# A change to a kernel

A Trainium2 kernel in Tile. Each change is traced through the code before it is run; then its result is given, and at the end why.

## The inputs

From the reference program:

~~~python
D_MODEL = 1024
BATCH = 1
SEQ = 512
DEPTH = 2
N_META = 16
CHUNK = 64
PAD = CHUNK - N_META
D_FF = 2816
EPS = 1e-6
N_MIXERS = 2
N_RET = (DEPTH + 1) // 2
N_GLA = DEPTH // 2
RET_HEADS = 4
RET_DK = D_MODEL // RET_HEADS
RET_DV = 2 * D_MODEL // RET_HEADS
RET_IN = 2 * D_MODEL + 4 * D_MODEL
ROPE_BASE = 10000.0
GLA_HEADS = 4
GLA_DK = D_MODEL // 2 // GLA_HEADS
GLA_DV = D_MODEL // GLA_HEADS
GLA_RANK = 16
GLA_TAU = 16.0
GLA_HK = GLA_HEADS * GLA_DK
GLA_HV = GLA_HEADS * GLA_DV
GLA_IN = 2 * GLA_HK + 2 * GLA_HV + GLA_RANK
kernel_name = "hybrid_retnet_gla_macaron_meta"
_drawn_inputs = setup_inputs
def setup_inputs(seed: int = 0) -> dict:
    key = jax.random.key(seed)
    ks = jax.random.split(key, 20)
    nrm = lambda k, shape, fan_in: jax.random.normal(k, shape, jnp.float32) * (fan_in ** -0.5)
    gain = lambda k, shape: 1.0 + 0.01 * jax.random.normal(k, shape, jnp.float32)
    return {
        "x": jax.random.normal(ks[0], (BATCH, SEQ, D_MODEL), jnp.float32),
        "meta_tokens": jax.random.normal(ks[1], (N_META, D_MODEL), jnp.float32),
        "norm_ffn1": gain(ks[2], (DEPTH, D_MODEL)),
        "ffn1_w_in": nrm(ks[3], (DEPTH, D_MODEL, 2 * D_FF), D_MODEL),
        "ffn1_w_out": nrm(ks[4], (DEPTH, D_FF, D_MODEL), D_FF),
        "norm_mix": gain(ks[5], (DEPTH, D_MODEL)),
        "norm_ffn2": gain(ks[6], (DEPTH, D_MODEL)),
        "ffn2_w_in": nrm(ks[7], (DEPTH, D_MODEL, 2 * D_FF), D_MODEL),
        "ffn2_w_out": nrm(ks[8], (DEPTH, D_FF, D_MODEL), D_FF),
        "ret_w_in": nrm(ks[9], (N_RET, D_MODEL, RET_IN), D_MODEL),
        "ret_head_norm": gain(ks[10], (N_RET, RET_HEADS, RET_DV)),
        "ret_w_out": nrm(ks[11], (N_RET, RET_HEADS * RET_DV, D_MODEL), RET_HEADS * RET_DV),
        "gla_w_in": nrm(ks[12], (N_GLA, D_MODEL, GLA_IN), D_MODEL),
        "gla_w_gate": nrm(ks[13], (N_GLA, GLA_RANK, GLA_HK), GLA_RANK),
        "gla_b_gate": 0.1 * jax.random.normal(ks[14], (N_GLA, GLA_HK), jnp.float32),
        "gla_head_norm": gain(ks[15], (N_GLA, GLA_HEADS, GLA_DV)),
        "gla_w_out": nrm(ks[16], (N_GLA, GLA_HV, D_MODEL), GLA_HV),
        "final_norm": gain(ks[17], (D_MODEL,)),
    }
def setup_inputs(seed=0):
    import zlib
    import numpy as np
    out = dict(_drawn_inputs(seed))
    spreads = {}
    factors = {'norm_ffn1': 6.463,
     'norm_mix': 3.266,
     'norm_ffn2': 26.076,
     'ret_head_norm': 31.301,
     'gla_b_gate': 3.061,
     'gla_head_norm': 64.0,
     'final_norm': 32.907}
    for name, (base, spread) in spreads.items():
        noise = np.random.default_rng([zlib.crc32(name.encode()), seed]).standard_normal(out[name].shape)
        drawn = base * np.exp(spread * noise) if base else spread * noise
        out[name] = __import__('jax').numpy.asarray(drawn.astype(out[name].dtype))
    for name, factor in factors.items():
        out[name] = (out[name] * factor).astype(out[name].dtype)
    return out
~~~

## The kernel

This version passes the check below. Parts that the changes do not touch are left out, as marked.

~~~python
import collections
from contextlib import ExitStack
import numpy as np
import concourse.bass as bass
import concourse.tile as tile
from concourse import mybir
from concourse._compat import with_exitstack
F32 = mybir.dt.float32
F32R = mybir.dt.float32r
I32 = mybir.dt.int32
AF = mybir.ActivationFunctionType
ALU = mybir.AluOpType
P = 128
D = 1024
KD = D // P
NM = 16
T = 528
EPS = 1e-6
NF = 22
GROUPS = ((0, 4), (4, 6), (6, 10), (10, 14), (14, 18), (18, 22))
HALVES = ((0, 264), (264, 528))
GHALVES = ((0, 272), (272, 528))
XHALVES = ((16, 272), (272, 528))
RH, RDV = 4, 512
JT = 112
JW = (112, 112, 112, 112, 80)
CUT = 112
BY_JT = ((0, 112, 4, 448), (448, 80, 1, 80))
BY_P = ((16, 128, 4, 512), (0, 128, 1, 16))
CW = 1024
PW = 512
AHEAD = 5
G_F1, G_MIX, G_F2, G_FIN, G_RH, G_GH, G_BG = 0, 16, 32, 48, 56, 72, 80
NG = 84
class Weights:
    UNIT = ("a11", "s2", "s1", "s3", "a12", "s4", "a22")
    def __init__(self, tc, ctx, raw_bufs=4, bufs=7):
        self.nc = tc.nc
        self.raw_pool = ctx.enter_context(tc.tile_pool(name="wraw", bufs=raw_bufs))
        self.pool = ctx.enter_context(tc.tile_pool(name="wsplit", bufs=bufs))
        self.raw_bufs, self.bufs = raw_bufs, bufs
        self.chunks, self.raw = [], {}
        self.plan, self.parts, self.sums = [], {}, {}
        self.loaded = self.done = self.split = self.taken = 0
        self.live = set()
        self.sum_pool = None
    def add(self, key, ap):
        n = ap.shape[1]
        c = len(self.chunks)
        self.chunks.append(ap)
        for o in range(0, n, PW):
            self.plan.append((key, c, o, min(PW, n - o), o + PW >= n))
    def add_unit(self, key, ap1, ap2, between):
        c = len(self.chunks)
        self.chunks += [ap1, ap2]
        for q in self.UNIT:
            if q == "s3":
                between()
            self.plan.append((key + (q,), c, q, PW, {"s4": c, "a22": c + 1}.get(q)))
    def _load(self):
        while self.loaded < min(self.done + self.raw_bufs, len(self.chunks)):
            ap = self.chunks[self.loaded]
            t = self.raw_pool.tile([P, CW], F32, tag="raw", name=f"raw{self.loaded}")
            self.nc.sync.dma_start(t[:, :ap.shape[1]], ap)
            self.raw[self.loaded] = t
            self.loaded += 1
    def _piece(self, c, q):
        V = self.nc.vector
# ... lines 69 to 73 left out
        if (c, q) not in self.sums:
# ... lines 75 to 77 left out
            t = self.sum_pool.tile([P, PW], F32, tag="wsum", name=f"w{q}_{c}")
# ... lines 79 to 81 left out
    def _split(self, upto):
        oldest = min(self.live, default=self.taken)
        upto = min(upto, len(self.plan), oldest + self.bufs)
        while self.split < upto:
# ... lines 86 to 89 left out
            hi = self.pool.tile([P, PW], F32R, tag="hi", name=f"whi{i}")
            lo = self.pool.tile([P, PW], F32R, tag="lo", name=f"wlo{i}")
# ... lines 92 to 99 left out
    def prime(self, n=None):
        bufs = self.raw_bufs
        self.raw_bufs = n or bufs
        self._load()
        self.raw_bufs = bufs
    def get(self, key):
        i = self.taken
        assert self.plan[i][0] == key, (self.plan[i][0], key)
        n = 1
        while len(key) == len(self.plan[i][0]) and i + n < len(self.plan) and self.plan[i + n][0] == key:
            n += 1
        self.taken += n
        self.live.update(range(i, i + n))
        self._split(i + n)
        return [(j,) + self.parts.pop(j) for j in range(i, i + n)]
    @staticmethod
    def at(w, c):
        _, hi, lo = w[c // PW]
        c %= PW
        return hi[:, c:c + P], lo[:, c:c + P]
    def fetch(self, ahead=AHEAD):
        self._split(self.taken + ahead)
    def free(self, w):
        self.live.difference_update(j for j, _, _ in w)
@with_exitstack
def trunk(ctx, tc, a):
    nc = tc.nc
    V, S, G = nc.vector, nc.scalar, nc.gpsimd
    const = ctx.enter_context(tc.tile_pool(name="const", bufs=1))
    resid = ctx.enter_context(tc.tile_pool(name="resid", bufs=1))
    upool = ctx.enter_context(tc.tile_pool(name="upool", bufs=1))
    tmp = ctx.enter_context(tc.tile_pool(name="tmp", bufs=2))
    acc = ctx.enter_context(tc.tile_pool(name="acc", bufs=4, space=bass.MemoryType.PSUM))
    W = Weights(tc, ctx)
    def plan_ffn(w_in, w_out, layer, which):
        def out(gi, ds):
            f0, f1 = GROUPS[gi]
            for d in ds:
                W.add((which, layer, "o", gi, d), w_out[layer, d, :, f0 * P:f1 * P])
        for gi, (f0, f1) in enumerate(GROUPS):
            if gi == 0:
                for f in range(f0, f1):
                    W.add((which, layer, "g", f), w_in[layer, f])
                    W.add((which, layer, "u", f), w_in[layer, NF + f])
                continue
            ds = list(range(KD))
            per = KD // (f1 - f0)
            for f in range(f0, f1, 2):
                for s, o in (("g", 0), ("u", NF)):
                    mine, ds = ds[:per], ds[per:]
                    W.add_unit((which, layer, s, f), w_in[layer, o + f], w_in[layer, o + f + 1],
                               lambda: out(gi - 1, mine[:per // 2]))
                    out(gi - 1, mine[per // 2:])
        out(len(GROUPS) - 1, range(KD))
    def plan_ro(h):
        for dp in range(4):
            W.add(("ro", h, dp), a["ret_o"][h, dp])
# ... lines 157 to 195 left out
    xa = resid.tile([P, KD, T], F32, name="xa")
    x = [xa[:, d, :] for d in range(KD)]
    xT = a["xT"].rearrange("(d p) t -> p d t", p=P)
    gains = const.tile([P, NG], F32, name="gains")
# ... lines 200 to 205 left out
    ident = const.tile([P, P], F32, name="ident")
    nc.sync.dma_start(ident, a["tri"][0])
    causal = const.tile([P, P], F32, name="causal")
    nc.sync.dma_start(causal, a["tri"][1])
    ones = const.tile([P, P], F32, name="ones")
    V.memset(ones, 1.0)
    half_neg = const.tile([P, 8], F32, name="half_neg")
    V.memset(half_neg, -0.5)
    uh = [upool.tile([P, T], F32R, tag=f"uh{d}", name=f"uh{d}") for d in range(KD)]
    ul = [upool.tile([P, T], F32R, tag=f"ul{d}", name=f"ul{d}") for d in range(KD)]
    rb = upool.tile([P, T], F32, tag="rb", name="rb")
    rc = upool.tile([P, 8], F32, tag="rc", name="rc")
    pend = collections.deque()
    def later(n, fn):
        pend.append([n, fn])
    def hook():
        W.fetch()
        if pend:
            pend[0][0] -= 1
            if pend[0][0] <= 0:
                pend.popleft()[1]()
    def drain_pending():
        while pend:
            pend.popleft()[1]()
    def mm3(ps, lh, ll, rh, rl, start, stop, **kw):
        nc.tensor.matmul(ps, lhsT=lh, rhs=rh, start=start, stop=False, **kw)
        nc.tensor.matmul(ps, lhsT=lh, rhs=rl, start=False, stop=False, **kw)
        nc.tensor.matmul(ps, lhsT=ll, rhs=rh, start=False, stop=stop, **kw)
    def acc_tile(name):
        return acc.tile([P, 2, 512], F32, tag="acc", name=name)
    def proj(ps_out, w, off, nk, xh, xl, rng):
        for k in range(nk):
            mm3(ps_out, *W.at(w, off + k * P),
                xh[k][:, rng[0]:rng[1]], xl[k][:, rng[0]:rng[1]], k == 0, k == nk - 1)
    def split(hi, lo, src):
        S.copy(hi, src)
        V.tensor_sub(lo, src, hi.bitcast(F32))
    def rsqrt_rows(sq, n, width, name, finish):
        w = 88 if n == 264 else 128
        nj = n // w
        st = acc_tile(f"st_{name}")[:, 0, :]
        for j in range(nj):
            nc.tensor.matmul(st[:w, j:j + 1], lhsT=sq[:, j * w:(j + 1) * w], rhs=ones[:, 0:1],
                             start=(j == 0), stop=(j == nj - 1), skip_group_check=True)
        ms = tmp.tile([P, 4], F32, tag="ms", name=f"ms_{name}")
        V.tensor_scalar(ms[:w, :nj], st[:w, :nj], 1.0 / width, EPS, ALU.mult, ALU.add)
        r = tmp.tile([P, 4], F32, tag="r", name=f"r_{name}")
        G.tensor_tensor(r[:w, :nj], ms[:w, :nj], half_neg[:w, :nj], ALU.pow)
        dg = tmp.tile([P, 512], F32, tag="dg", name=f"dg_{name}", bufs=1)
        V.tensor_tensor(dg[:w, :n].rearrange("p (j t) -> p j t", j=nj),
                        ident[:w, :w].unsqueeze(1).broadcast_to([w, nj, w]),
                        r[:w, :nj].unsqueeze(2).broadcast_to([w, nj, w]), ALU.mult)
        def spread():
            bc = acc_tile(f"bc_{name}")[:, 0, :]
            nc.tensor.matmul(bc[:, :n], lhsT=ones[:w, :], rhs=dg[:w, :n], start=True, stop=True)
            finish(bc)
        return spread
    count = [0]
    def enter(gcol, by):
        count[0] += 1
        name = f"n{count[0]}"
        t0 = min(b[0] for b in by)
        sq = tmp.tile([P, T], F32, tag="sqa", name=f"sqa_{name}", bufs=1)
        def scaled(d):
            g = gains[:, gcol + d:gcol + d + 1]
            split_scaled(uh[d][:, t0:], ul[d][:, t0:], x[d][:, t0:], g)
        def squared(d):
            if d == 0:
                S.activation(sq[:, t0:], x[0][:, t0:], AF.Square)
            else:
                t = tmp.tile([P, T], F32, tag="sg", name=f"sq_{name}_{d}")
                S.activation(t[:, t0:], x[d][:, t0:], AF.Square)
                V.tensor_add(sq[:, t0:], sq[:, t0:], t[:, t0:])
            if d == KD - 1:
                later(1, stats)
        def feed(d):
            scaled(d)
            if d >= 2:
                squared(d - 2)
            if d == KD - 1:
                squared(d - 1)
                squared(d)
        def stats():
            st = acc_tile(f"st_{name}")[:, 0, :]
            col, first = 0, True
            cols = []
            for b0, w, nb, _ in by:
                for j in range(nb):
                    nc.tensor.matmul(st[:w, col + j:col + j + 1], lhsT=sq[:, b0 + j * w:b0 + (j + 1) * w],
                                     rhs=ones[:, 0:1], start=first, stop=b0 == by[-1][0] and j == nb - 1,
                                     skip_group_check=True)
                    first = False
                cols.append(col)
                col += nb
            dg = tmp.tile([P, T], F32, tag="dg", name=f"dg_{name}", bufs=1)
            for (b0, w, nb, m), c in zip(by, cols):
                ms = tmp.tile([P, 4], F32, tag="ms", name=f"ms_{name}{c}")
                V.tensor_scalar(ms[:w, :nb], st[:w, c:c + nb], 1.0 / D, EPS, ALU.mult, ALU.add)
                r = rc[:w, c:c + nb]
                G.tensor_tensor(r, ms[:w, :nb], half_neg[:w, :nb], ALU.pow)
                n = m // nb
                V.tensor_tensor(dg[:w, b0:b0 + m].rearrange("p (j t) -> p j t", j=nb),
                                ident[:w, :n].unsqueeze(1).broadcast_to([w, nb, n]),
                                r.unsqueeze(2).broadcast_to([w, nb, n]), ALU.mult)
            def spread():
                for b0, w, nb, m in by:
                    bc = acc_tile(f"bc_{name}_{b0}")[:, 0, :]
                    nc.tensor.matmul(bc[:, :m], lhsT=ones[:w, :], rhs=dg[:w, b0:b0 + m], start=True, stop=True)
                    S.copy(rb[:, b0:b0 + m], bc[:, :m])
            later(2, spread)
        feed.scaled, feed.squared, feed.gcol = scaled, squared, gcol
        return feed
    def split_scaled(hi, lo, src, by_row):
        S.activation(hi, src, AF.Copy, scale=by_row)
        V.scalar_tensor_tensor(lo, src, by_row, hi.bitcast(F32), ALU.mult, ALU.subtract)
    def pair(t, halves):
        return t[:, halves[0][0]:halves[1][1]].rearrange("p (b t) -> p b t", b=2)
    def width(halves):
        return halves[0][1] - halves[0][0]
    def ffn(which, layer, halves, gcol, feed):
        me = f"{which}{layer}"
        (a0, a1), (b0, b1) = halves
        wd = a1 - a0
        with tc.tile_pool(name=f"h_{me}", bufs=10) as hp, tc.tile_pool(name=f"t_{me}", bufs=1) as tp, \
                tc.tile_pool(name=f"s_{me}", bufs=4) as sp:
            W.sum_pool = sp
            th = [tp.tile([P, 4, 264], F32R, tag=f"th{k}", name=f"th{me}{k}") for k in range(4)]
            tl = [tp.tile([P, 4, 264], F32R, tag=f"tl{k}", name=f"tl{me}{k}") for k in range(4)]
            def hidden(f, hh, hl, up):
                hh.append(hp.tile([P, T], F32R, tag="hh", name=f"hh{me}{f}"))
                hl.append(hp.tile([P, T], F32R, tag="hl", name=f"hl{me}{f}"))
                split(hh[-1][:, a0:], hl[-1][:, a0:], up[:, a0:])
            def tiles(s, f):
                return tmp.tile([P, T], F32, tag={"g": "sg", "u": "hf"}[s], name=f"{s}{me}{f}")
            def normed(k, r0, r1):
                t = tmp.tile([P, T], F32, tag=("sqa", "dg")[k // 4], name=f"un{me}{k}_{r0}", bufs=1)
                V.scalar_tensor_tensor(t[:, r0:r1], x[k][:, r0:r1], gains[:, gcol + k:gcol + k + 1], rb[:, r0:r1],
                                       ALU.mult, ALU.mult)
                return t
            def sums(k):
                u1, u2 = normed(k, a0, b1), normed(k + 4, a0, b1)
                t = tp.tile([P, 4, 264], F32, tag="tt", name=f"tt{me}{k}")
                V.tensor_sub(t[:, 0, :wd], u1[:, b0:b1], u1[:, a0:a1])
                V.tensor_sub(t[:, 1, :wd], u2[:, b0:b1], t[:, 0, :wd])
                V.tensor_sub(t[:, 2, :wd], u2[:, b0:b1], u1[:, b0:b1])
                V.tensor_sub(t[:, 3, :wd], u2[:, a0:a1], t[:, 1, :wd])
                split(th[k][:, :, :wd], tl[k][:, :, :wd], t[:, :, :wd])
            def renorm(k, r0, r1):
                t = normed(k, r0, r1)
                split(uh[k][:, r0:r1], ul[k][:, r0:r1], t[:, r0:r1])
            def unit(s, f, first, mid, done):
                xy, zz = acc_tile(f"xy{me}{s}{f}"), acc_tile(f"z{me}{s}{f}")
                ps = {"X": xy[:, 0, :wd], "Y": xy[:, 1, :wd], "Z": zz[:, 0, :wd]}
                su = tp.tile([P, 4, 264], F32, tag="su", name=f"su{me}{s}{f}")
                s1, s5, u2, u3 = (su[:, i, :wd] for i in range(4))
                started = set()
                def quarter(q, into, what):
                    w = W.get((which, layer, s, f, q))
                    for k in range(4):
                        if what[0] == "t":
                            i = int(what[1]) - 1
                            rh, rl = th[k][:, i, :wd], tl[k][:, i, :wd]
                        else:
                            kk = k + 4 * (int(what[1]) - 1)
                            r0, r1 = halves[int(what[2]) - 1]
                            rh, rl = uh[kk][:, r0:r1], ul[kk][:, r0:r1]
                        mm3(ps[into], *W.at(w, k * P), rh, rl, k == 0 and into not in started, k == 3, skip_group_check=True)
                    started.add(into)
                    W.free(w)
                    hook()
                quarter("a11", "X", "b11")
                S.copy(s1, ps["X"])
                quarter("s2", "Y", "t2")
                V.tensor_add(u2, ps["Y"], s1)
                quarter("s1", "Z", "t1")
                S.copy(s5, ps["Z"])
                mid()
                quarter("s3", "Y", "t3")
                V.tensor_add(u3, ps["Y"], s1)
                quarter("a12", "X", "b21")
                done(0, 0, None, ps["X"])
                quarter("s4", "Z", "b22")
                done(0, 1, ps["Z"], u2)
                done(1, 1, u3, s5)
                quarter("a22", "Y", "t4")
                done(1, 0, ps["Y"], s1)
            prev = None
            for gi, (f0, f1) in enumerate(GROUPS):
                hh, hl = [], []
                for f in range(f0, f1 if gi == 0 else f0):
                    ps = {}
                    for s in "gu":
                        w = W.get((which, layer, s, f))
                        ps[s] = acc_tile(f"p{me}{s}{f}")
                        for hf, (r0, r1) in enumerate(halves):
                            proj(ps[s][:, hf, :wd], w, 0, KD, uh, ul, (r0, r1))
                            if hf == 1:
                                W.free(w)
                            hook()
                    if f == 0:
                        drain_pending()
                    sg, up = tiles("g", f), tiles("u", f)
                    V.tensor_mul(pair(sg, halves), ps["g"][:, :, :wd], pair(rb, halves))
                    S.activation(sg[:, a0:], sg[:, a0:], AF.Silu)
                    V.tensor_mul(pair(up, halves), ps["u"][:, :, :wd], pair(rb, halves))
                    V.tensor_mul(up[:, a0:], up[:, a0:], sg[:, a0:])
                    hidden(f, hh, hl, up)
                    sums(f)
                if gi == 0:
                    for k in range(KD):
                        renorm(k, a0, a1)
                    for k in range(4, KD):
                        renorm(k, b0, b1)
                todo = prev or []
                per = KD // (f1 - f0)
                for f in range(f0, f0 if gi == 0 else f1, 2):
                    sg, up = [], []
                    for s in "gu":
                        res = [tiles(s, f + i) for i in range(2)]
                        mine, todo = todo[:per], todo[per:]
                        def done(i, hf, a_, b_):
                            o = res[i][:, halves[hf][0]:halves[hf][1]]
                            if s == "g":
                                if a_ is None:
                                    S.activation(o, b_, AF.Silu)
                                else:
                                    V.tensor_add(o, a_, b_)
                                    S.activation(o, o, AF.Silu)
                            else:
                                g = sg[i][:, halves[hf][0]:halves[hf][1]]
                                if a_ is None:
                                    V.tensor_mul(o, b_, g)
                                else:
                                    V.tensor_add(o, a_, b_)
                                    V.tensor_mul(o, o, g)
                        unit(s, f, gi == 1 and f == f0 and s == "g", lambda: [st() for st in mine[:per // 2]], done)
                        for st in mine[per // 2:]:
                            st()
# ... lines 444 to 453 left out
                else:
                    out_last(key, hh, hl, halves, 0.5)
    def out_steps(name, key, hh, hl, halves, scale, feed, per=1):
        nk, wd = len(hh), width(halves)
        ws = {}
# ... lines 459 to 473 left out
    def out_proj(*args, **kw):
        for st in out_steps(*args, **kw):
            st()
    def out_last(key, hh, hl, halves, scale):
        nk, wd = len(hh), width(halves)
        tail = 4
        sqa = [upool.tile([P, T], F32, tag=f"ul{hf}", name=f"sqf{hf}") for hf in range(2)]
        ws, ps, xg = {}, {}, {}
        out_a = a["out"].rearrange("(d p) t -> p d t", p=P)
        def evac(d, hf):
            r0, r1 = halves[hf]
            V.scalar_tensor_tensor(x[d][:, r0:r1], ps[d][:, hf, :wd], scale, x[d][:, r0:r1], ALU.mult, ALU.add)
            if d == 0:
                S.activation(sqa[hf][:, :wd], x[0][:, r0:r1], AF.Square)
            else:
                t = tmp.tile([P, T], F32, tag="hf", name=f"sqf{hf}_{d}")
                S.activation(t[:, :wd], x[d][:, r0:r1], AF.Square)
                V.tensor_add(sqa[hf][:, :wd], sqa[hf][:, :wd], t[:, :wd])
            if hf == 1:
                xg[d] = upool.tile([P, wd], F32, tag=f"uh{d}", name=f"xg{d}")
                S.activation(xg[d], x[d][:, r0:r1], AF.Copy, scale=gains[:, G_FIN + d:G_FIN + d + 1])
        def first_half(bc):
            r0, r1 = halves[0]
            for q in range(4):
                y = upool.tile([P, T], F32, tag=f"ul{2 + q}", name=f"y{q}")[:, :2 * wd]
                for i in range(2):
                    d = 2 * q + i
                    V.scalar_tensor_tensor(y[:, i * wd:(i + 1) * wd], x[d][:, r0:r1], gains[:, G_FIN + d:G_FIN + d + 1], bc[:, :wd],
                                           ALU.mult, ALU.mult)
                nc.sync.dma_start(out_a[:, 2 * q:2 * q + 2, :], y.rearrange("p (b t) -> p b t", b=2))
        for d in range(KD):
            ws[d] = W.get(key(d))
            ps[d] = acc_tile(f"pl_{d}")
            for hf, (r0, r1) in enumerate(halves[:1 if d >= KD - tail else 2]):
                proj(ps[d][:, hf, :wd], ws[d], 0, nk, hh, hl, (r0, r1))
                if hf == 1:
                    W.free(ws[d])
                hook()
            for hf in range(1 if d >= KD - tail else 2):
                evac(d, hf)
        later(1, lambda: later(1, rsqrt_rows(sqa[0], wd, D, "fa", first_half)))
        for d in range(KD - tail, KD):
            ps[d] = acc_tile(f"pl2_{d}")
            r0, r1 = halves[1]
            proj(ps[d][:, 1, :wd], ws[d], 0, nk, hh, hl, (r0, r1))
            W.free(ws[d])
            hook()
            evac(d, 1)
        drain_pending()
        drain_pending()
        yt = [acc_tile(f"yt{j}") for j in range(2)]
        def turn(d):
            for j in range(2):
                nc.tensor.transpose(yt[j][:, d // 4, (d % 4) * P:(d % 4 + 1) * P], xg[d][:, j * P:(j + 1) * P], ident)
        for d in range(KD - 2):
            turn(d)
        st = acc_tile("st_fb")[:, 0, :]
        for j in range(2):
            nc.tensor.matmul(st[:, j:j + 1], lhsT=sqa[1][:, j * P:(j + 1) * P], rhs=ones[:, 0:1],
                             start=(j == 0), stop=(j == 1), skip_group_check=True)
        for d in range(KD - 2, KD):
            turn(d)
        ms = tmp.tile([P, 4], F32, tag="ms", name="ms_fb")
        V.tensor_scalar(ms[:, :2], st[:, :2], 1.0 / D, EPS, ALU.mult, ALU.add)
        r = tmp.tile([P, 4], F32, tag="r", name="r_fb")
        G.tensor_tensor(r[:, :2], ms[:, :2], half_neg[:, :2], ALU.pow)
        for b in range(2):
            for j in range(2):
                ys = (tmp.tile([P, T], F32, tag="hf", name=f"yb{j}{b}") if j else
                      upool.tile([P, T], F32, tag=f"ul{6 + b}", name=f"yb{j}{b}"))[:, :512]
                if j == 0:
                    S.activation(ys, yt[j][:, b, :], AF.Copy, scale=r[:, j:j + 1])
                else:
                    V.tensor_scalar(ys, yt[j][:, b, :], r[:, j:j + 1], None, ALU.mult)
                nc.sync.dma_start(a["out_b"][j * P:(j + 1) * P, b * 512:(b + 1) * 512], ys)
    def retention(feed):
        with tc.tile_pool(name="retp", bufs=1) as rp:
            og = {}
            def out(h, fd=None):
                out_proj(f"r{h}", lambda dp: ("ro", h, dp), og[h][0], og[h][1], HALVES, 1.0, fd, per=2)
            for h in range(RH):
                tabs, qk = {}, {}
                for i, s in enumerate("qk"):
                    tabs[s] = rp.tile([P, 2, T], F32, tag="rope" + s, name=f"rope{s}{h}")
                    nc.sync.dma_start(tabs[s], a["rope"][h, i])
                def rope(s):
                    ps = []
                    for m in range(2):
                        w = W.get(("rqk", (0 if s == "q" else 8) + 2 * h + m))
                        ps.append(acc_tile(f"p{s}{h}{m}"))
                        for hf, r in enumerate(HALVES):
                            proj(ps[m][:, hf, :264], w, 0, KD, uh, ul, r)
                            if hf == 1:
                                W.free(w)
                            hook()
                    if h == 0 and s == "q":
                        drain_pending()
                    tab = tabs[s]
                    for c in range(2):
                        V.tensor_mul(tab[:, c, :], tab[:, c, :], rb)
                    for m, (ca, cb, op) in enumerate(((0, 1, ALU.subtract), (1, 0, ALU.add))):
                        pa = tmp.tile([P, T], F32, tag="sg", name=f"ra{s}{h}{m}")
                        pb = tmp.tile([P, T], F32, tag="hf", name=f"rb{s}{h}{m}")
                        V.tensor_mul(pair(pa, HALVES), ps[0][:, :, :264], pair(tab[:, ca, :], HALVES))
                        V.tensor_mul(pair(pb, HALVES), ps[1][:, :, :264], pair(tab[:, cb, :], HALVES))
                        V.tensor_tensor(pa, pa, pb, op)
                        qk[s, m] = [rp.tile([P, T], F32R, tag=f"{s}{i}{m}", name=f"{s}{i}{m}_{h}") for i in range(2)]
# ... lines 581 to 586 left out
                for m in range(4):
                    w = W.get(("rv", h, m))
                    pv = acc_tile(f"pv{h}{m}")
                    for hf, r in enumerate(HALVES):
                        proj(pv[:, hf, :264], w, 0, KD, uh, ul, r)
                        if hf == 1:
                            W.free(w)
                        hook()
                    vt.append(rp.tile([P, T], F32, tag=f"gs{m}", name=f"vt{h}{m}"))
                    S.copy(pair(vt[m], HALVES), pv[:, :, :264])
                vh = rp.tile([P, 5, RDV], F32R, tag="vh", name=f"vh{h}")
                vl = rp.tile([P, 5, RDV], F32R, tag="vl", name=f"vl{h}")
                def turn(j):
                    j0, jw = j * JT, JW[j]
                    tv = acc_tile(f"tv{h}{j}")[:, 0, :]
                    for m in range(4):
                        nc.tensor.transpose(tv[:jw, m * P:(m + 1) * P], vt[m][:, j0:j0 + jw], ident)
                    split_scaled(vh[:jw, j, :], vl[:jw, j, :], tv[:jw, :], rc[:jw, j:j + 1])
                ph, pl, sgs = [], [], []
                def score(j):
                    j0, jw = j * JT, JW[j]
                    sc = acc_tile(f"sc{h}{j}")
                    ph.append(rp.tile([P, T - j0], F32R, tag=f"ph{j}", name=f"ph{h}{j}"))
                    pl.append(rp.tile([P, T - j0], F32R, tag=f"pl{j}", name=f"pl{h}{j}"))
                    segs = HALVES if j == 0 else ((j0, T),)
                    n = segs[0][1] - segs[0][0]
                    for b, (i0, i1) in enumerate(segs):
# ... lines 614 to 622 left out
                def gate(m):
                    w = W.get(("rg", h, m))
                    pg = acc_tile(f"pg{h}{m}")
                    sg = rp.tile([P, T], F32, tag=f"gs{m}", name=f"gs{h}{m}")
                    for hf, r in enumerate(HALVES):
                        proj(pg[:, hf, :264], w, 0, KD, uh, ul, r)
                        if hf == 1:
                            W.free(w)
                        hook()
                    V.tensor_mul(pair(sg, HALVES), pg[:, :, :264], pair(rb, HALVES))
                    S.activation(sg, sg, AF.Silu)
                    sgs.append(sg)
# ... lines 635 to 639 left out
                sqs = tmp.tile([P, T], F32, tag="sqa", name=f"osq{h}", bufs=1)
                for m in range(4):
# ... lines 642 to 654 left out
                    t = sqs if m == 0 else tmp.tile([P, T], F32, tag="sg", name=f"osq{h}{m}")
# ... lines 656 to 665 left out
                og[h] = [[rp.tile([P, T], F32R, tag=tags[i][m], name=f"og{i}{h}{m}") for m in range(4)]
                         for i in range(2)]
                def finish(q0, q1, h=h, sgs=sgs):
                    def fin(bc):
                        for m in range(4):
                            t = tmp.tile([P, T], F32, tag="hf", name=f"og{h}{m}{q0}")[:, :q1 - q0]
                            V.tensor_mul(t, sgs[m][:, q0:q1], bc[:, :q1 - q0])
                            split(og[h][0][m][:, q0:q1], og[h][1][m][:, q0:q1], t)
                    return fin
                def stats(sqs=sqs, h=h, finish=finish):
                    for q, (q0, q1) in enumerate(HALVES):
                        later(1, rsqrt_rows(sqs[:, q0:q1], q1 - q0, RDV, f"ro{h}{q}", finish(q0, q1)))
# ... lines 678 to 680 left out
                    drain_pending()
            out(RH - 1, feed)
    def gla(feed):
        with tc.tile_pool(name="glap", bufs=1) as gp:
            masks = gp.tile([P, 7, P], I32, tag="masks", name="masks")
            nc.sync.dma_start(masks, a["lmask"])
            zh = gp.tile([P, T], F32R, tag="goh00", name="zh")
            zl = gp.tile([P, T], F32R, tag="gol00", name="zl")
            A = gp.tile([P, 4, T], F32, tag="A", name="A")
            def proj_tiles(tiles, done_fn):
                for t in tiles:
                    w = W.get(t)
                    ps = acc_tile("pg_" + "_".join(map(str, t)))
                    for hf, (r0, r1) in enumerate(GHALVES):
                        proj(ps[:, hf, :r1 - r0], w, 0, KD, uh, ul, (r0, r1))
                        if hf == 1:
                            W.free(w)
                        hook()
                    done_fn(t, ps)
            def banks(ps, n=256):
                flat = ps.rearrange("p b t -> p (b t)")
                return flat[:, 16:16 + 2 * 496].rearrange("p (b t) -> p b t", b=2)[:, :, :n]
            Q, K, Km = {}, {}, {}
            def gates():
                wg = W.get(("gw",))
                ab = gp.tile([P, 4, T], F32, tag="v0", name="gab")
                for h in range(4):
                    ps = acc_tile(f"gate{h}")
                    for q, (q0, q1) in enumerate(HALVES):
                        mm3(ps[:, q, :q1 - q0], *W.at(wg, h * P),
                            zh[:, q0:q1], zl[:, q0:q1], True, True)
                    b = gains[:, G_BG + h:G_BG + h + 1]
                    S.activation(pair(ab[:, h, :], HALVES), ps[:, :, :264], AF.Abs, bias=b)
                    V.tensor_scalar(pair(A[:, h, :], HALVES), ps[:, :, :264], b, 0.0, ALU.add, ALU.min)
                S.activation(ab, ab, AF.Exp, scale=-1.0)
                S.activation(ab, ab, AF.Ln, bias=1.0)
# ... lines 717 to 721 left out
            FIRST = (0, 768, 512, 1152)
            def qk_done(t, ps):
                kind, h = t[0], t[1] if len(t) > 1 else 0
                if kind == "gz":
                    drain_pending()
                    z = tmp.tile([P, T], F32, tag="hf", name="gz")
# ... lines 728 to 733 left out
                if "Q" not in pr:
                    pr["Q"] = gp.tile([P, 2, 512], F32, tag="Q", name=f"Q{p}")
                    pr["K"] = gp.tile([P, 2, 512], F32, tag="K", name=f"K{p}")
                    pr["Km"] = gp.tile([P, 2, P], F32, tag="Km", name=f"Km{p}")
# ... lines 738 to 744 left out
            def levels(p, filler):
                pr = pairs[p]
                Qt, Kt, Km_ = pr["Q"], pr["K"], pr["Km"]
                Pd = gp.tile([P, 2, 512], F32, tag="Pd", name=f"Pd{p}")
                tot = A[:, 2 * p:2 * p + 2, NM:]
                def tile_scores(name):
                    ps = acc_tile(name)
                    for j in range(2):
                        for J in range(4):
                            nc.tensor.matmul(ps[:, j, J * P:(J + 1) * P], lhsT=Kt[:, j, J * P:(J + 1) * P],
                                             rhs=Qt[:, j, J * P:(J + 1) * P], start=(J == 0), stop=(J == 3),
                                             skip_group_check=True)
                    return ps
# ... lines 758 to 763 left out
                def advance(s, tot, keys=True):
                    nb = 512 // (2 * s)
                    new = gp.tile([P, 2, nb], F32, tag=f"tot{s}", name=f"tot{p}_{s}") if keys else None
# ... lines 767 to 791 left out
                PF = [gp.tile([P, 2, 1280], F32R, tag=f"PF{i}", name=f"PF{i}{p}") for i in range(2)]
# ... lines 793 to 808 left out
                for s in (1, 2, 4, 8):
# ... lines 810 to 814 left out
                    if s < 8:
                        new = gp.tile([P, 2, nb], F32, tag=f"mt{s}", name=f"mt{p}_{s}")
# ... lines 817 to 827 left out
                PM = [gp.tile([P, 2, 512], F32R, tag="QK"[i], name=f"PM{i}{p}") for i in range(2)]
                split(PM[0], PM[1], ps)
                pr.update(PF=PF, PM=PM)
            def values(p):
                pr = pairs[p]
                pr["v"] = [gp.tile([P, 5, 512], F32R, tag=f"v{i}", name=f"v{i}{p}") for i in range(2)]
# ... lines 834 to 836 left out
                for j in range(2):
                    for m in range(2):
                        for hf in range(2):
                            def step(j=j, m=m, hf=hf):
                                if hf == 0:
                                    hold["w"] = W.get(("gv", 2 * p + j, m))
                                    hold["ps"] = acc_tile(f"gv{p}{j}{m}")
                                proj(hold["ps"][:, hf, :264], hold["w"], 0, KD, uh, ul, HALVES[hf])
                                if hf == 1:
                                    W.free(hold["w"])
                                hook()
                                if hf == 1:
                                    if not vt:
                                        tv = gp.tile([P, 4, T], F32, tag="PF0", name=f"vt{p}")
                                        vt.update({(q // 2, q % 2): tv[:, q, :] for q in range(4)})
                                    S.copy(pair(vt[j, m], HALVES), hold["ps"][:, :, :264])
                            steps.append(step)
                def turn(jt):
                    t0, c = (0, 4) if jt == 0 else (NM + (jt - 1) * P, jt - 1)
                    tv = acc_tile(f"tv{p}{jt}")[:, 0, :]
                    for j in range(2):
                        for m in range(2):
                            nc.tensor.transpose(tv[:, (2 * j + m) * P:(2 * j + m + 1) * P], vt[j, m][:, t0:t0 + P], ident)
                    split_scaled(pr["v"][0][:, jt, :], pr["v"][1][:, jt, :], tv, rc[:, c:c + 1])
                steps.append(lambda: [turn(jt) for jt in range(5)])
                return steps
            def gate_steps(p):
                pr = pairs[p]
                pr["sg"] = {}
                steps = []
                for j in range(2):
                    for m in range(2):
                        def step(j=j, m=m):
                            w = W.get(("gg", 2 * p + j, m))
                            pg = acc_tile(f"gg{p}{j}{m}")
                            sg = gp.tile([P, 512], F32, tag=f"gsg{m}", name=f"gsg{p}{j}{m}")
                            for q, (q0, q1) in enumerate(XHALVES):
                                proj(pg[:, q, :q1 - q0], w, 0, KD, uh, ul, (q0, q1))
                                if q == 1:
                                    W.free(w)
                                hook()
                            V.tensor_mul(sg.rearrange("p (b t) -> p b t", b=2), pg[:, :, :256], pair(rb, XHALVES))
                            S.activation(sg, sg, AF.Silu)
                            pr["sg"][j, m] = sg
                        steps.append(step)
                return steps
            def pv(p, j):
                pr = pairs[p]
                h = 2 * p + j
                po = acc_tile(f"go{h}")
                vh, vl = pr["v"]
                for m in range(2):
# ... lines 889 to 895 left out
                ob = gp.tile([P, 2, 512], F32, tag="Pd", name=f"gob{h}")
                V.tensor_copy(ob, po)
                s2 = tmp.tile([P, T], F32, tag="sg", name=f"gs2{h}")
                s1 = tmp.tile([P, T], F32, tag="sqa", name=f"gs1{h}", bufs=1)
# ... lines 900 to 902 left out
                def fin(bc):
                    for m in range(2):
                        gc = gains[:, G_GH + 2 * h + m:G_GH + 2 * h + m + 1]
                        t = tmp.tile([P, 528], F32, tag="hf", name=f"gt{h}{m}")
                        V.scalar_tensor_tensor(t[:, :512], ob[:, m, :], gc, bc, ALU.mult, ALU.mult)
                        V.tensor_mul(t[:, :512], t[:, :512], pr["sg"][j, m])
                        if p == 0:
                            oh = gp.tile([P, T], F32R, tag=f"goh{j}{m}", name=f"goh{h}{m}")
                            ol = gp.tile([P, T], F32R, tag=f"gol{j}{m}", name=f"gol{h}{m}")
                        else:
                            if m == 0:
                                both = gp.tile([P, 4, T], F32R, tag=("A", "v0")[j], name=f"gohl{h}")
# ... lines 915 to 919 left out
            def run(steps):
                for st in steps:
                    st()
# ... lines 923 to 951 left out
                def filler(n=1):
                    for _ in range(n):
                        if queue:
                            queue.popleft()()
# ... lines 956 to 1007 left out
    def cols(w, n):
        m = w.shape[1] // n
        return np.ascontiguousarray(w.reshape(KD, P, m, n).transpose(2, 1, 0, 3)).reshape(m, P, KD * n)
# ... lines 1011 to 1036 left out
def kernel(**inputs):
# ... lines 1038 to 1041 left out
    for name, arr in _layout(inputs).items():
        arrays[f"in_{name}"] = arr
        aps[name] = nc.dram_tensor(f"in_{name}", arr.shape, mybir.dt.from_np(arr.dtype), kind="ExternalInput").ap()
    aps["out"] = nc.dram_tensor("out_0", (D, 256), F32, kind="ExternalOutput").ap()
    aps["out_b"] = nc.dram_tensor("out_1", (256, D), F32, kind="ExternalOutput").ap()
# ... lines 1047 to 1052 left out
~~~

## The check

Each version is built for the chip and then run in the instruction-level simulator with its race detector on. The run must end, and the outputs must be finite and agree with the reference within bounds. A version can fail by a data race, a semaphore race, a deadlock, NaN or inf, wrong values, a read of memory that it has not written, or a refusal by the build. The simulator fills memory that was never written with NaN and refuses most reads of bytes that still belong to an earlier tile. Tile gives a tile its slot at its first write; tiles of one tag take their slots in the order in which the code first writes them, while other ready work may be reordered; a deadlock over slots is found when the kernel is built. The race detector takes semaphore waits and drains, with what follows from them, as order. Queue order serves between TensorE's matmuls and transposes, except in the row-tile case below; on another engine it does not order a compute instruction's write after an earlier compute instruction's read, whatever the distance. It also counts as data races, when nothing orders them, two engines on one PSUM bank and 32-partition quadrant, reads included; two matmuls from different row tiles of one tiling mode into one bank and quadrant; and two Pool instructions in which different Q7 cores both read or both write the same 16 partitions, the cores being counted from each operand's start partition. A wait on an engine's compute instruction covers its earlier compute instructions. Most reads of SBUF or PSUM bytes last written under another tensor's name are refused, padding included.

## Change 1, to the kernel above

~~~diff
--- before.py
+++ after.py
@@ -129,7 +129,7 @@
     resid = ctx.enter_context(tc.tile_pool(name="resid", bufs=1))
     upool = ctx.enter_context(tc.tile_pool(name="upool", bufs=1))
     tmp = ctx.enter_context(tc.tile_pool(name="tmp", bufs=2))
-    acc = ctx.enter_context(tc.tile_pool(name="acc", bufs=4, space=bass.MemoryType.PSUM))
+    acc = ctx.enter_context(tc.tile_pool(name="acc", bufs=2, space=bass.MemoryType.PSUM))
     W = Weights(tc, ctx)
     def plan_ffn(w_in, w_out, layer, which):
         def out(gi, ds):
@@ -215,6 +215,7 @@
     ul = [upool.tile([P, T], F32R, tag=f"ul{d}", name=f"ul{d}") for d in range(KD)]
     rb = upool.tile([P, T], F32, tag="rb", name="rb")
     rc = upool.tile([P, 8], F32, tag="rc", name="rc")
+    count = [0]
     pend = collections.deque()
     def later(n, fn):
         pend.append([n, fn])
@@ -231,8 +232,20 @@
         nc.tensor.matmul(ps, lhsT=lh, rhs=rh, start=start, stop=False, **kw)
         nc.tensor.matmul(ps, lhsT=lh, rhs=rl, start=False, stop=False, **kw)
         nc.tensor.matmul(ps, lhsT=ll, rhs=rh, start=False, stop=stop, **kw)
+    other = {}
+    def psum_pool(kind):
+        pool = tc.tile_pool(name=f"{kind}{count[0]}", bufs=4 if kind == "single" else 2, space=bass.MemoryType.PSUM)
+        count[0] += 1
+        return pool
     def acc_tile(name):
+        other["turn"] = not other.get("turn")
+        if other["kind"] == "pair" and other["turn"]:
+            return other["pool"].tile([P, 2, 512], F32, tag="acc", name=name)
         return acc.tile([P, 2, 512], F32, tag="acc", name=name)
+    def bank(name):
+        if other["kind"] == "pair":
+            return acc_tile(name)[:, 0, :]
+        return other["pool"].tile([P, 512], F32, tag="bank", name=name)
     def proj(ps_out, w, off, nk, xh, xl, rng):
         for k in range(nk):
             mm3(ps_out, *W.at(w, off + k * P),
@@ -243,7 +256,7 @@
     def rsqrt_rows(sq, n, width, name, finish):
         w = 88 if n == 264 else 128
         nj = n // w
-        st = acc_tile(f"st_{name}")[:, 0, :]
+        st = bank(f"st_{name}")
         for j in range(nj):
             nc.tensor.matmul(st[:w, j:j + 1], lhsT=sq[:, j * w:(j + 1) * w], rhs=ones[:, 0:1],
                              start=(j == 0), stop=(j == nj - 1), skip_group_check=True)
@@ -256,11 +269,10 @@
                         ident[:w, :w].unsqueeze(1).broadcast_to([w, nj, w]),
                         r[:w, :nj].unsqueeze(2).broadcast_to([w, nj, w]), ALU.mult)
         def spread():
-            bc = acc_tile(f"bc_{name}")[:, 0, :]
+            bc = bank(f"bc_{name}")
             nc.tensor.matmul(bc[:, :n], lhsT=ones[:w, :], rhs=dg[:w, :n], start=True, stop=True)
             finish(bc)
         return spread
-    count = [0]
     def enter(gcol, by):
         count[0] += 1
         name = f"n{count[0]}"
@@ -286,7 +298,7 @@
                 squared(d - 1)
                 squared(d)
         def stats():
-            st = acc_tile(f"st_{name}")[:, 0, :]
+            st = bank(f"st_{name}")
             col, first = 0, True
             cols = []
             for b0, w, nb, _ in by:
@@ -309,7 +321,7 @@
                                 r.unsqueeze(2).broadcast_to([w, nb, n]), ALU.mult)
             def spread():
                 for b0, w, nb, m in by:
-                    bc = acc_tile(f"bc_{name}_{b0}")[:, 0, :]
+                    bc = bank(f"bc_{name}_{b0}")
                     nc.tensor.matmul(bc[:, :m], lhsT=ones[:w, :], rhs=dg[:w, b0:b0 + m], start=True, stop=True)
                     S.copy(rb[:, b0:b0 + m], bc[:, :m])
             later(2, spread)
@@ -327,8 +339,9 @@
         (a0, a1), (b0, b1) = halves
         wd = a1 - a0
         with tc.tile_pool(name=f"h_{me}", bufs=10) as hp, tc.tile_pool(name=f"t_{me}", bufs=1) as tp, \
-                tc.tile_pool(name=f"s_{me}", bufs=4) as sp:
+                tc.tile_pool(name=f"s_{me}", bufs=4) as sp, psum_pool("single") as pp:
             W.sum_pool = sp
+            other.update(kind="single", pool=pp)
             th = [tp.tile([P, 4, 264], F32R, tag=f"th{k}", name=f"th{me}{k}") for k in range(4)]
             tl = [tp.tile([P, 4, 264], F32R, tag=f"tl{k}", name=f"tl{me}{k}") for k in range(4)]
             def hidden(f, hh, hl, up):
@@ -354,8 +367,7 @@
                 t = normed(k, r0, r1)
                 split(uh[k][:, r0:r1], ul[k][:, r0:r1], t[:, r0:r1])
             def unit(s, f, first, mid, done):
-                xy, zz = acc_tile(f"xy{me}{s}{f}"), acc_tile(f"z{me}{s}{f}")
-                ps = {"X": xy[:, 0, :wd], "Y": xy[:, 1, :wd], "Z": zz[:, 0, :wd]}
+                ps = {b: bank(f"{b}{me}{s}{f}")[:, :wd] for b in "XYZ"}
                 su = tp.tile([P, 4, 264], F32, tag="su", name=f"su{me}{s}{f}")
                 s1, s5, u2, u3 = (su[:, i, :wd] for i in range(4))
                 started = set()
@@ -393,21 +405,30 @@
             for gi, (f0, f1) in enumerate(GROUPS):
                 hh, hl = [], []
                 for f in range(f0, f1 if gi == 0 else f0):
-                    ps = {}
+                    ps, outs = {}, {}
                     for s in "gu":
                         w = W.get((which, layer, s, f))
-                        ps[s] = acc_tile(f"p{me}{s}{f}")
+                        if (2 * f + (s == "u")) % 3 < 2:
+                            t = acc_tile(f"p{me}{s}{f}")
+                            ps[s] = [t[:, hf, :wd] for hf in range(2)]
+                            outs[s] = [(t[:, :, :wd], lambda t: pair(t, halves))]
+                        else:
+                            ps[s] = [bank(f"p{me}{s}{f}{hf}")[:, :wd] for hf in range(2)]
+                            outs[s] = [(ps[s][hf], lambda t, hf=hf: t[:, halves[hf][0]:halves[hf][1]])
+                                       for hf in range(2)]
                         for hf, (r0, r1) in enumerate(halves):
-                            proj(ps[s][:, hf, :wd], w, 0, KD, uh, ul, (r0, r1))
+                            proj(ps[s][hf], w, 0, KD, uh, ul, (r0, r1))
                             if hf == 1:
                                 W.free(w)
                             hook()
                     if f == 0:
                         drain_pending()
                     sg, up = tiles("g", f), tiles("u", f)
-                    V.tensor_mul(pair(sg, halves), ps["g"][:, :, :wd], pair(rb, halves))
+                    for o, view in outs["g"]:
+                        V.tensor_mul(view(sg), o, view(rb))
                     S.activation(sg[:, a0:], sg[:, a0:], AF.Silu)
-                    V.tensor_mul(pair(up, halves), ps["u"][:, :, :wd], pair(rb, halves))
+                    for o, view in outs["u"]:
+                        V.tensor_mul(view(up), o, view(rb))
                     V.tensor_mul(up[:, a0:], up[:, a0:], sg[:, a0:])
                     hidden(f, hh, hl, up)
                     sums(f)
@@ -527,7 +548,7 @@
                 nc.tensor.transpose(yt[j][:, d // 4, (d % 4) * P:(d % 4 + 1) * P], xg[d][:, j * P:(j + 1) * P], ident)
         for d in range(KD - 2):
             turn(d)
-        st = acc_tile("st_fb")[:, 0, :]
+        st = bank("st_fb")
         for j in range(2):
             nc.tensor.matmul(st[:, j:j + 1], lhsT=sqa[1][:, j * P:(j + 1) * P], rhs=ones[:, 0:1],
                              start=(j == 0), stop=(j == 1), skip_group_check=True)
@@ -547,7 +568,8 @@
                     V.tensor_scalar(ys, yt[j][:, b, :], r[:, j:j + 1], None, ALU.mult)
                 nc.sync.dma_start(a["out_b"][j * P:(j + 1) * P, b * 512:(b + 1) * 512], ys)
     def retention(feed):
-        with tc.tile_pool(name="retp", bufs=1) as rp:
+        with tc.tile_pool(name="retp", bufs=1) as rp, psum_pool("pair") as pp:
+            other.update(kind="pair", pool=pp)
             og = {}
             def out(h, fd=None):
                 out_proj(f"r{h}", lambda dp: ("ro", h, dp), og[h][0], og[h][1], HALVES, 1.0, fd, per=2)
@@ -598,7 +620,7 @@
                 vl = rp.tile([P, 5, RDV], F32R, tag="vl", name=f"vl{h}")
                 def turn(j):
                     j0, jw = j * JT, JW[j]
-                    tv = acc_tile(f"tv{h}{j}")[:, 0, :]
+                    tv = bank(f"tv{h}{j}")
                     for m in range(4):
                         nc.tensor.transpose(tv[:jw, m * P:(m + 1) * P], vt[m][:, j0:j0 + jw], ident)
                     split_scaled(vh[:jw, j, :], vl[:jw, j, :], tv[:jw, :], rc[:jw, j:j + 1])
@@ -681,7 +703,8 @@
                     drain_pending()
             out(RH - 1, feed)
     def gla(feed):
-        with tc.tile_pool(name="glap", bufs=1) as gp:
+        with tc.tile_pool(name="glap", bufs=1) as gp, psum_pool("pair") as pp:
+            other.update(kind="pair", pool=pp)
             masks = gp.tile([P, 7, P], I32, tag="masks", name="masks")
             nc.sync.dma_start(masks, a["lmask"])
             zh = gp.tile([P, T], F32R, tag="goh00", name="zh")
@@ -853,7 +876,7 @@
                             steps.append(step)
                 def turn(jt):
                     t0, c = (0, 4) if jt == 0 else (NM + (jt - 1) * P, jt - 1)
-                    tv = acc_tile(f"tv{p}{jt}")[:, 0, :]
+                    tv = bank(f"tv{p}{jt}")
                     for j in range(2):
                         for m in range(2):
                             nc.tensor.transpose(tv[:, (2 * j + m) * P:(2 * j + m + 1) * P], vt[j, m][:, t0:t0 + P], ident)
~~~

### Trace

1. Hunks in order.
- `acc` goes from `bufs=4` to `bufs=2`; its tiles stay [P,2,512] fp32, two banks each.
- `count = [0]` moves earlier; names only.
- New `psum_pool` ("single": 4 slots, "pair": 2 slots). `acc_tile` alternates between `acc` and the phase pool under "pair". New `bank`: a [P,512] tile of tag "bank" under "single", half an `acc_tile` under "pair".
- `rsqrt_rows`, `stats`, `spread`: `st` and `bc` come from `bank`.
- `ffn` opens a "single" pool and sets `other`.
- `unit`: X, Y, Z become three `bank` tiles.
- Group 0: some g/u accumulators become two `bank` tiles; the `V.tensor_mul` runs per piece.
- `out_last`: `st_fb` comes from `bank`.
- `retention`, `gla`: open a "pair" pool; `tv` comes from `bank`.

2. PSUM space. The Trainium skill's page "PSUM — Partial Sum Buffer" gives 8 banks of 2 KiB per partition. `acc`: 2 × 4096 B = 8192 B. "single": 4 × 2048 B = 8192 B. "pair": 2 × 4096 B = 8192 B. Either phase totals 16384 B, exactly the limit. Each phase pool closes with its `with`, so only one is open beside `acc`.

3. Is `other["kind"]` set before the first use? `feed` takes no PSUM tile; `squared(7)` only queues `later(1, stats)`. `stats` runs from `hook()`, inside a phase, after `other.update`. The top-level driver is left out. Pool names `single{count}` bump `count`, so later `n{count}` names still rise and stay distinct.

4. Does a pending closure carry a PSUM tile over a pool's close? `stats` is queued by the last `feed(7)` of a phase; no tile exists until it runs. The printed output projections call `hook()` before their evacuation; `out_steps` is left out. `st` is written and read within `stats`; `bc` within `spread`. Of the tiles made in `stats`, `spread` captures only `dg`, in SBUF. If `stats` runs at the next phase's first `hook()`, it takes the new pool or, under "pair", possibly `acc`.

5. FFN group 0, slots. Index 2f+(s=="u") runs 0..7; residue 2 falls at 2 (f=1 g) and 5 (f=2 u), which use banks.
- f=0: g takes acc slot A, u takes slot B. Hook 1 runs `stats` (bank `st`), and two hooks later `spread` writes at most two `bc` banks. These banks are read by `tensor_scalar` and `S.copy(rb…)`, neither of which needs `acc`. Then the two muls free A and B.
- f=1: g takes two banks, u waits for A, which the f=0 mul frees.
- f=2: g takes an acc slot, u two banks. f=3: both acc.
At most two acc tiles are written before their readers are traced, so no cycle forms.

6. Shapes of the new muls. Bank case: `o` is [P,wd], `view(sg)` is `t[:, halves[hf][0]:halves[hf][1]]`, wd = 264 or 256 wide; `hf=hf` binds correctly. Acc case is the earlier form; the lambda's `t` is its own argument. Each mul runs on VectorE with one PSUM input and `rb` in SBUF, which is legal. The two muls write disjoint columns of `sg`, together covering `a0:` through 528 before the Silu.

7. `unit`. X, Y, Z are first written by `a11`, `s2`, `s1`, each with `start` at k==0, so each bank's written-bits are cleared by its own first matmul. `s3`, `a12`, `s4`, `a22` accumulate onto their own bank. `mid()` runs output steps through `acc_tile`, now with both acc slots free of `unit`. The next unit's X takes the fourth bank; its Y needs the slot of the old X, released after `done(0, 0, None, ps["X"])`; its Z needs old Y, released after `done(1, 0, …)`. Both readers precede in the code and need no new bank. `S.copy(s1, ps["X"])` and `V.tensor_add(u2, ps["Y"], s1)` touch different banks.

8. `out_last`, called inside `ffn`, so kind is "single" and `acc_tile` has two slots. First loop: `pl_d` is evacuated in its own trip, d=0..7, one live at a time. Second loop: hook at d=4 runs `rsqrt_rows` (bank `st_fa`), hook at d=5 runs `spread` and `first_half(bc)` with bank `bc_fa`; `pl2_d` is read by `evac(d, 1)` each trip. Then `yt[0]` and `yt[1]` take both acc slots once `pl2_6` and `pl2_7` are evacuated. They are held until `ys`, which needs `r`, which needs `st`. Does `st` need an acc slot? `st = bank("st_fb")` takes a free single bank, which closes the cycle suspected. `yt[0]` is read only by ScalarE and `yt[1]` only by VectorE.

9. Retention under alternation. Each pool has two slots and gets every second request, so request n shares a pool with n−2 and needs n−4 released if all rotate, or any free slot. Tightest printed case: h=0, `rope("q")`. Requests in order: ps[0] (pool 1), `st` (pool 2, at hook 1), ps[1] (pool 1), then at hook 3 `bc_0` (pool 2) and `bc_448` (pool 1).

10. Follow `bc_448`. Pool 1 has two slots. ps[0] was written by both halves of m=0. ps[1] was first written by `proj(ps[m][:, hf, :264]…)` at m=1, hf=0, before hook 3. Count check: `later(2, spread)` is queued during hook 1; hook 2 lowers it to 1; hook 3 to 0 and runs it. Both slots of pool 1 are therefore held when `bc_448` is first written.

11. Who releases them? ps[0] and ps[1] are read by `V.tensor_mul(pair(pa, HALVES), ps[0][:, :, :264], pair(tab[:, ca, :], HALVES))` and its partner. `tab` is first scaled by `V.tensor_mul(tab[:, c, :], tab[:, c, :], rb)`, which reads all 528 columns of `rb`. Columns 448:528 come from `S.copy(rb[:, b0:b0 + m], bc[:, :m])` on `bc_448`. So `bc_448` waits for a slot, the slots wait for the muls, and the muls wait for `bc_448`. With four shared slots, `st` was released and both `bc` tiles fitted; now the released slot of `st` lies in pool 2, which `bc_448` cannot use.

12. Does timing of `stats` alter this? Starting parity only swaps the pools. If `stats` had run earlier, `spread` at hook 1 or 2 gives ps[0] (1), `bc_0` (2), `bc_448` (1), ps[1] (2), which fits. That needs a hook after `feed(7)` in the previous phase; `drain_pending()` at `h == 0 and s == "q"` and the printed hook-then-evacuate order point to `stats` still pending, though `out_steps` is left out. Both `by` tuples have two entries, so two `bc` tiles arise either way.

13. `gla`: `proj_tiles` first tile (1), `st` (2), then `qk_done("gz")` drains: `bc` (1), `bc` (2); this fits two per pool. `levels` and `pv` are mostly left out.

14. Weighing. Space and operands close on printed lines, and the FFN slots too but for the omitted `out_steps`. The slot cycle of steps 9–11 holds on every schedule if `stats` fires at retention's first hook, since same-tag tiles are first written in code order. It rests partly on the omitted `out_steps`. The forecast is a deadlock over PSUM slots found at build, before any simulation.

Verdict before the run: it deadlocks (chance of passing: 17 in 100).

### Result

The version deadlocked.

~~~text
DeadlockException: Deadlock detected!
Tile ropeq1_5936 (needed by I-5937, InstDMACopy from kernel.py::580) is waiting for a slot of tag 'ropeq' of pool 'retp' (bufs=1); all of that tag's slots are held by ropeq0_4933.
Tile ropek1_5938 (needed by I-5939, InstDMACopy from kernel.py::580) is waiting for a slot of tag 'ropek' of pool 'retp' (bufs=1); all of that tag's slots are held by ropek0_4935.
Tile bc_n2_448_5049 (needed by I-5050, InstMatmult from kernel.py::325) is waiting for a slot of tag 'acc' of pool 'pair4' (bufs=2); all of that tag's slots are held by pq00_4937, pq01_5011.
Tile whi207_5381 (needed by I-5383, InstTensorCopy from kernel.py::92) is waiting for a slot of tag 'hi' of pool 'wsplit' (bufs=7); all of that tag's slots are held by whi196_4968, whi197_5036, whi200_5127, whi201_5180, whi204_5265, whi205_5320, whi206_5326.
Tile raw104_5385 (needed by I-5386, InstDMACopy from kernel.py::64) is waiting for a slot of tag 'raw' of pool 'wraw' (bufs=4); all of that tag's slots are held by raw100_5125, raw101_5184, raw102_5263, raw103_5324.
If the tiles on a line above must be live at the same time, raise bufs= for their tag or give some of them another tag.
  line 1070, in kernel: with tile.TileContext(nc) as tc:
~~~

## Trying a fix

Steps 9–11 found it: `bc_n2_448` is their `bc_448`, `pair4` their pool 1, `pq00` and `pq01` the held `ps[0]` and `ps[1]`. The other four lines are likely knock-on waits. Pair phases need four shared slots, not alternation between fixed pairs.

~~~diff
--- before.py
+++ after.py
@@ -130,5 +130,4 @@
     upool = ctx.enter_context(tc.tile_pool(name="upool", bufs=1))
     tmp = ctx.enter_context(tc.tile_pool(name="tmp", bufs=2))
-    acc = ctx.enter_context(tc.tile_pool(name="acc", bufs=2, space=bass.MemoryType.PSUM))
     W = Weights(tc, ctx)
     def plan_ffn(w_in, w_out, layer, which):
@@ -235,12 +234,10 @@
     other = {}
     def psum_pool(kind):
-        pool = tc.tile_pool(name=f"{kind}{count[0]}", bufs=4 if kind == "single" else 2, space=bass.MemoryType.PSUM)
+        pool = tc.tile_pool(name=f"{kind}{count[0]}", bufs=2 if kind == "wide" else 4, space=bass.MemoryType.PSUM)
         count[0] += 1
         return pool
     def acc_tile(name):
-        other["turn"] = not other.get("turn")
-        if other["kind"] == "pair" and other["turn"]:
-            return other["pool"].tile([P, 2, 512], F32, tag="acc", name=name)
-        return acc.tile([P, 2, 512], F32, tag="acc", name=name)
+        pool = other["pool" if other["kind"] == "pair" else "wide"]
+        return pool.tile([P, 2, 512], F32, tag="acc", name=name)
     def bank(name):
         if other["kind"] == "pair":
@@ -340,7 +337,7 @@
         wd = a1 - a0
         with tc.tile_pool(name=f"h_{me}", bufs=10) as hp, tc.tile_pool(name=f"t_{me}", bufs=1) as tp, \
-                tc.tile_pool(name=f"s_{me}", bufs=4) as sp, psum_pool("single") as pp:
+                tc.tile_pool(name=f"s_{me}", bufs=4) as sp, psum_pool("wide") as wp, psum_pool("single") as pp:
             W.sum_pool = sp
-            other.update(kind="single", pool=pp)
+            other.update(kind="single", wide=wp, pool=pp)
             th = [tp.tile([P, 4, 264], F32R, tag=f"th{k}", name=f"th{me}{k}") for k in range(4)]
             tl = [tp.tile([P, 4, 264], F32R, tag=f"tl{k}", name=f"tl{me}{k}") for k in range(4)]
~~~

Retention and `gla` get four shared two-bank slots again, 4 × 4096 B = 16384 B, so `bc_448` can take the slot `st` or `bc_0` frees. `ffn` keeps two wide slots and four single banks, also 16384 B. All PSUM pools now close between phases; a left-out line that names `acc` or takes a tile outside a phase would break. The printed lines show neither, so a pass is likely. Chance of passing: 87 in 100.

The patched version passed the check.

The run confirms that the cycle is gone and that the left-out lines run without a trunk-wide `acc`; the patched version was not run on a chip. The patch cures the fault for the check. It gives up the alternation and the PSUM pool that spans phases, and keeps `ffn`'s banks. "Pair phases need four shared slots" is too strong: here, alternating only the wide requests would put `ps[0]` and `ps[1]` in different pools and leave a slot in each for the `bank` tiles.

## Why change 1 failed

The rule comes from the message and the check: a tile waits for a slot of its own tag and pool, so a slot freed in another pool does not help it. Before the change all five tiles shared one pool of four slots, and the slot of `st` came free without needing `rb`. The build finds the cycle; its waits cannot be met in any order.

On a chip. The build stops while the instructions are being ordered, so no program exists and nothing reaches a chip.

The trace in hindsight. The forecast was right. Steps 9 to 11 decided it, and the hook count in step 10 holds. The message settles the doubt of steps 12 and 14: `stats` was still pending on entering retention, and the phase pool was the one filled. Steps 3, 4 and 12 rested on the left-out driver and `out_steps`; step 13 rested on the left-out call of `proj_tiles`, which decides that the `gz` tile comes first. The pass of the patched version fits steps 5 to 8, since `ffn` keeps its two wide slots and four banks. One detail of step 7 is false: the next unit's Z does not need the slot of the old Y, because any free slot of the tag serves and `done(0, 1, ps["Z"], u2)` reads the old Z before the last read of the old Y. The conclusion of the step stands; its remark on `mid()` rests on the left-out `out_steps`.

To carry over. When the slots of one pool are split among smaller pools or tags, list the requests in code order, deferred ones included, with the pool and tag each lands in. Check that no tile waits for slots whose holders can all be released only after that tile's result.
